# A change to a kernel

A Trainium2 kernel in raw Bass. Each change is traced through the code before it is run; then its result is given, and at the end why.

## The inputs

From the reference program:

~~~python
D_MODEL = 2048
BATCH = 1
SEQ = 256
DEPTH = 1
MEM_LEN = 256
A_HEADS = 6
A_HEAD_DIM = 128
A_KV_RANK = 256
IDX_HEADS = 16
IDX_DIM = 64
TOPK_MAX = 256
Q_BLOCK = 128
B_HEADS = 12
B_KV_HEADS = 2
B_HEAD_DIM = 64
WINDOW = 128
BAND_BLOCK = 128
C_HEADS = 4
C_HEAD_DIM = 128
NUM_BUCKETS = 32
MAX_DISTANCE = 128
EPS = 1e-6
A_WIDTH = A_HEADS * A_HEAD_DIM
B_WIDTH = B_HEADS * B_HEAD_DIM
B_KV_WIDTH = B_KV_HEADS * B_HEAD_DIM
C_WIDTH = C_HEADS * C_HEAD_DIM
N_BRANCH = 3
IN_SIZES = (A_WIDTH, A_KV_RANK, IDX_HEADS * IDX_DIM, IDX_DIM, IDX_HEADS, A_WIDTH,
            B_WIDTH, B_KV_WIDTH, B_KV_WIDTH, B_WIDTH,
            C_WIDTH, C_WIDTH,
            N_BRANCH * D_MODEL)
IN_COLS = sum(IN_SIZES)
N_META = 16
POOL_WIDTH = D_MODEL // 2
POOL_WINDOWS = (2, 4, 8, 16)
N_POOL_GROUPS = len(POOL_WINDOWS)
POOL_GROUP_DIM = POOL_WIDTH // N_POOL_GROUPS
CONV_WIDTH = D_MODEL // 2
CONV_KERNEL = 31
D_FF = 4 * D_MODEL
IN_COLS_2 = POOL_WIDTH + 2 * CONV_WIDTH + 2 * D_MODEL
def setup_inputs(seed=0):
    out = dict(first_inputs(seed))
    for name, value in second_inputs(seed + 1).items():
        if name != "x":
            out[name + "_2"] = value
    return out
def setup_inputs(seed=0):
    import zlib
    import numpy as np
    out = dict(_drawn_inputs(seed))
    spreads = {}
    factors = {'norm_g': 2.907,
     'kv_norm_g': 8.0,
     'idx_k_ln_g': 4.277,
     'idx_k_ln_b': 7.786,
     'q_norm_a': 8.0,
     'k_norm_a': 8.0,
     'q_norm_b': 8.0,
     'k_norm_b': 8.0,
     'sinks_b': 200.0,
     'mem_norm_g': 8.0,
     'q_norm_c': 8.0,
     'k_norm_c': 8.0,
     'gate_bias': 8.0,
     'b_dw_2': 200.0,
     'conv_ln_b_2': 200.0,
     'meta_2': 6.211,
     'g_pre_mix_2': 8.0,
     'pool_scale_2': 8.0,
     'conv_ln_g_2': 64.0,
     'g_post_mix_2': 8.0,
     'g_pre_mlp_2': 8.0,
     'g_post_mlp_2': 8.0}
    for name, (base, spread) in spreads.items():
        noise = np.random.default_rng([zlib.crc32(name.encode()), seed]).standard_normal(out[name].shape)
        drawn = base * np.exp(spread * noise) if base else spread * noise
        out[name] = __import__('jax').numpy.asarray(drawn.astype(out[name].dtype))
    for name, factor in factors.items():
        out[name] = (out[name] * factor).astype(out[name].dtype)
    return out
~~~

## The kernel

This version passes the check below. Parts that the changes do not touch are left out, as marked.

~~~python
import math
from contextlib import ExitStack
import numpy as np
import concourse.bass as bass
from concourse import mybir
F32 = mybir.dt.float32
F32R = mybir.dt.float32r
ALU = mybir.AluOpType
ACT = mybir.ActivationFunctionType
AX = mybir.AxisListType.X
P = 128
D = 2048
KT = D // P
T = 256
META = 16
TM = T + META
A_HEADS, B_HEADS, C_HEADS = 6, 12, 4
IDX_HEADS, IDX_DIM, B_DIM = 16, 64, 64
TOPK = min(256, T // 4)
WINDOW = 128
BUCKETS, MAX_DISTANCE = 32, 128
# ... lines 22 to 26 left out
EPS, LN_EPS = 1e-6, 1e-5
# ... lines 28 to 36 left out
E_AQ, E_CKV, E_IQ = 0, 6, 8
L_AGATE, L_BQ, L_BK, L_BV, L_BGATE, L_CQ, L_CGATE = 0, 6, 12, 13, 14, 20, 24
ROWS0 = [("gate_bias", 48), ("norm_g", 16), ("mem_norm_g", 16), ("g_pre_mix_2", 16), ("g_post_mix_2", 16), ("g_pre_mlp_2", 16)]
ROWS1 = [("g_post_mlp_2", 16), ("pool_scale_2", 8), ("b_dw_2", 8), ("conv_ln_g_2", 8), ("conv_ln_b_2", 8), ("kv_norm_g", 2),
         ("q_norm_a", 1), ("k_norm_a", 1), ("q_norm_c", 1), ("k_norm_c", 1)]
HALF_ROWS = ["q_norm_b", "k_norm_b", "idx_k_ln_g", "idx_k_ln_b"]
DW_ROWS = TAPS * (CONV_W // P)
# ... lines 44 to 47 left out
N0 = sum(n for _, n in ROWS0)
N1 = sum(n for _, n in ROWS1) + len(HALF_ROWS)
PARAM_GROUPS = [(0, N0), (N0, N1), (N0 + N1, DW_ROWS // 2), (N0 + N1 + DW_ROWS // 2, DW_ROWS // 2)]
PARAMS = _at
DVE_TILES = 6
POOL_ORDER = (3, 2, 1, 0)
# ... lines 54 to 69 left out
def repeat(eng, count, unroll, body, chain=None, links=0):
# ... lines 71 to 87 left out
        self.w, self.col0, self.slabs, self.rhs, self.wide, self.cols, self.stride, self.row0 = w, col0, slabs, rhs, wide, cols, stride, row0
# ... lines 89 to 91 left out
        self.steps, self.parts, self.unroll = steps, parts, unroll
# ... lines 93 to 104 left out
def build(nc, A, out):
    ctx = ExitStack()
    with ctx:
        ctx.enter_context(nc.sbuf_tensor("arena", [P, 53200], F32))
        BASE = 16512
        def at(name, kb, shape, dt=F32):
            return nc.alloc_sbuf_tensor_at(name, shape, dt, offset=BASE + int(kb * KB))
        def sem(name):
            return ctx.enter_context(nc.semaphore(name))
# ... lines 114 to 116 left out
        params = at("params", 64, [P, PARAMS])
        ident = at("ident", 66, [P, P])
        ones = at("ones", 66.5, [P, P])
        blocks = at("blocks", 67, [P, P])
        center = at("center", 67.5, [IDX_DIM, P])
        square = at("square", 68, [P, 2, 2 * TM])
        sumsq = at("sumsq", 72.25, [P, 2, TM])
        rstd = at("rstd", 74.5, [P, 2 * T])
        tmp = at("tmp", 76.5, [P, 2, 2 * TM])
        gate = at("gate", 80.75, [P, 2, 2 * TM])
        Z = 85
        hT = at("hT", Z, [P, KT, 2, T], F32R)
        late = at("late", Z + 32, [P, 28, T])
        mem_pair = at("mem_pair", Z + 32, [P, KT, 2, T], F32R)
        mkv = at("mkv", Z + 114, [P, 8, T])
        mem_in = at("mem_in", Z + 64, [P, 2, D])
        x_in = at("x_in", Z + 80, [P, 2, D])
        turned = at("turned", Z + 96, [P, KT, T])
# ... lines 135 to 152 left out
        small = at("small", 65.71875, [P, 72])
# ... lines 154 to 157 left out
        h1 = at("h1", Z, [P, KT, TM])
        uT = at("uT", Z + 17, [P, KT, 2, TM], F32R)
# ... lines 160 to 168 left out
        gate_b = at("gate_b", Z + 102.25, [P, KT, T])
        m_pair = at("m_pair", Z + 17, [P, KT, 2, T], F32R)
        mixed = at("mixed", Z + 52, [P, KT, T])
        u2 = at("u2", Z + 17, [P, KT, 2, T], F32R)
# ... lines 173 to 178 stand in the diff
        relT = at("relT", Z + 2.5, [A_HEADS + B_HEADS, BUCKETS])
        brow = at("brow", Z + 3, [A_HEADS + B_HEADS, 2 * T])
        zrow = at("zrow", Z + 5, [A_HEADS + B_HEADS, 2 * T])
        acc = ctx.enter_context(nc.psum_tensor("acc", [P, 4, 512], F32))
        aux = ctx.enter_context(nc.psum_tensor("aux", [P, 4, 512], F32))
        spill_x = nc.dram_tensor("spill_x", [P, KT, T], F32, kind="Internal").ap()
        NB = A_HEADS + B_HEADS
        bias_dram = nc.dram_tensor("bias_rows", [NB, 2 * T], F32, kind="Internal")
        iw = small[:, 0:32].rearrange("p (t h) -> p t h", t=2)
        negmax = small[:, 32:36].rearrange("p (b t) -> p b t", b=2)
        denom = small[:, 36:40].rearrange("p (b t) -> p b t", b=2)
# ... lines 190 to 195 stand in the diff
        S = {}
        def s(name):
            if name not in S:
                S[name] = sem(name)
            return S[name]
        starts = bucket_starts()
        A = {n: (v[0] if v.shape[0] == 1 else v) for n, v in A.items()}
        def column(name, k=0):
            return params[:, COL[name] + k:COL[name] + k + 1]
        def tiles_of(src, first, n):
            return src[:, first:first + n, :].rearrange("p a t -> p (a t)")
        def norm(src, first, n, mat, inv, group, gain, both=False):
            return (tiles_of(src, first, n), n * T, mat, inv, both, group, COL[gain])
        HEAD_NORMS = [(ikn[:], T, blocks, 1.0 / IDX_DIM, False, ("ikw", 0), COL["idx_k_ln_g"])]
# ... lines 210 to 220 left out
        INDEX_AT = {"early": {21: 0, 22: 2, 25: 4, 26: 6, 29: 8, 30: 10}, "late": {0: 12, 1: 14}}
# ... lines 222 to 224 left out
        HEADS = [("A", h) for h in range(A_HEADS)] + [("C", h) for h in range(C_HEADS)] + [("B", h) for h in range(B_HEADS)]
        HEAD_AT = {"late": {12 + 4 * h: h for h in range(6)},
                   "w_up_a": {4 * h: 6 + h for h in range(11)},
                   "w_up_c": {6 + 4 * h: 17 + h for h in range(5)}}
        META_AT = 8
# ... lines 230 to 236 stand in the diff
            return (0, P) if t == 0 else (P, 3 * P)
        def logits_of(n):
            a, b = (lg, ptb) if HEADS[n][0] == "A" else (lg_bc, ptb_bc)
            width = 4 * P if HEADS[n][0] == "C" else 3 * P
# ... lines 241 to 247 left out
        jobs = {}
# ... lines 249 to 255 left out
        for w, b, slabs, before in (("w_up_a", 0, [3, 3], 0), ("w_up_c", 2, [2, 2], 3), ("w_up_b", 1, [3, 3], 5)):
# ... lines 257 to 276 left out
        for name, job in order:
# ... lines 278 to 305 left out
        def stream(eng, split, name, body=None, chain=None, links=0, beside=None):
# ... lines 307 to 328 left out
        def multiply(pe, job, i, u, beside=None):
            for idx, (p, part, k0, kt, last) in enumerate(job.pieces):
# ... lines 331 to 339 left out
                for j in range(p.cols // P):
                    bk = acc[:, 2 * bank + j, :]
                    for k in range(kt):
# ... lines 343 to 354 left out
                        else:
                            pe.matmul(bk[:, 0:T], low, a, start=False, stop=False, skip_group_check=True)
                            mm = pe.matmul(bk, high, both, start=False, stop=final, skip_group_check=True)
# ... lines 358 to 360 left out
        def group_done(eng, job, i, u, part=0):
            g, bank, last = job.group(i, u, part)
            eng.wait_ge(used, PAIRS + last + 1)
            return acc[:, 2 * bank:2 * bank + 2, :], g
        def folded(name, group):
            return 2 + jobs[name].group0 + group + 1
        def fold(dve, dst, banks):
            return dve.tensor_reduce(dst, banks.rearrange("p j (h t) -> p j t h", h=2), AX, ALU.add)
        block = ctx.enter_context(nc.Block())
        @block.sync
        def _(sp):
# ... lines 372 to 382 stand in the diff
                    sp.dma_start(prow[at_row:at_row + 1, 1, half * 64:half * 64 + 64], A[name].rearrange("(a n) -> a n", a=1)).then_inc(s("params_in"), 16)
                at_row += 1
            taps = A["w_dw_2"].rearrange("t (c n) -> (t c) n", n=P)
            for half in range(2):
# ... lines 387 to 401 stand in the diff
            link = Chain(pool, pool_link)
            link(pool.memset(ones[:], 1.0))
            link(pool.memset(ident[:], 0.0))
            link(pool.affine_select(out=ident[:], in_=ident[:], compare_op=ALU.not_equal, fill=1.0, base=0,
# ... lines 406 to 410 left out
            pool.sem_inc(s("consts"), 1)
            def gather_squares(count, first, width=2 * T, done=0):
                view = sumsq.rearrange("p a t -> p (a t)")[:, 0:width]
                for r in range(count):
                    q = first + r
                    pool.wait_ge(s("squared"), q + 1)
                    if r == 0:
                        pool.tensor_copy(view, square[:, q % 2, 0:width]).then_inc(s("gathered"), 1)
# ... lines 419 to 434 stand in the diff
            pool.dma_start(toep[:], bass.AP(bias_dram, 0, [[1, P], [2 * T, NB], [1, T]])).then_inc(s("toep_in"), 16)
            pool.wait_ge(s("flip_copied"), NB // 2)
            pool.affine_select(out=toep[:], in_=toep[:], compare_op=ALU.is_ge, fill=NEG, base=P,
                               pattern=[[0, NB], [-1, T]], channel_multiplier=1).then_inc(s("toep_masked"), 1)
# ... lines 439 to 469 left out
                def body(i, u):
                    n = steps0 + i
                    pool.wait_ge(s("sig_ready"), n + 1)
                    pool.wait_ge(s("up_ready"), n + 1)
                    d2 = dst[:, bass.ds(i * 2, 2), :].rearrange("p a t -> p (a t)")
                    if add:
                        link(pool.tensor_tensor(gate[:, 1, 0:2 * T], gate[:, 0, 0:2 * T], tmp[:, 1, 0:2 * T], ALU.mult))
                        pool.tensor_tensor(d2, d2, gate[:, 1, 0:2 * T], ALU.add).then_inc(s("merged_step"), 1)
                    else:
                        pool.tensor_tensor(d2, gate[:, 0, 0:2 * T], tmp[:, 1, 0:2 * T], ALU.mult).then_inc(s("merged_step"), 1)
                    if beside:
                        beside(i)
# ... lines 482 to 495 left out
            def add_square(q, parity, first=False):
                pool.wait_ge(s("squared"), q + 1)
                sq = square[:, parity, 0:2 * T].rearrange("p (a t) -> p a t", a=2)
                if first:
                    pool.tensor_copy(sumsq[:, :, META:TM], sq).then_inc(s("gathered"), 1)
                else:
                    pool.wait_ge(s("gathered"), q)
                    pool.tensor_tensor(sumsq[:, :, META:TM], sumsq[:, :, META:TM], sq, ALU.add).then_inc(s("gathered"), 1)
# ... lines 504 to 536 left out
            for q, g in enumerate(POOL_ORDER):
# ... lines 538 to 550 left out
                pool.sem_inc(s("d_ready"), 1)
            conv_taps(8 * TAPS)
            merge("pool_out", m, 24, False)
            for g in range(8):
                pool.wait_ge(s("up_ready"), 32 + g + 1)
                pool.wait_ge(s("gate_b_sig"), g + 1)
                v = tmp[:, g % 2, 0:2 * T]
                link(pool.tensor_tensor(v, v, gate_b[:, 2 * g:2 * g + 2, :].rearrange("p a t -> p (a t)"), ALU.mult))
                d2 = m[:, 2 * g:2 * g + 2, :].rearrange("p a t -> p (a t)")
# ... lines 560 to 565 stand in the diff
            def add_down(q):
                job = jobs[f"w_down{q}"]
                def body(i, u):
                    g = i * job.unroll + u
# ... lines 570 to 617 stand in the diff
                if q is not None:
                    src, width, _, _, _, (job, group), _ = HEAD_NORMS[q]
                    if q == 0:
                        act.wait_ge(s("ik_copied"), 1)
                    act.wait_ge(acc_free, folded(job, group))
                    if q >= 1:
                        act.wait_ge(s("head_stats"), q)
                    act.activation(square[:, 0, 0:width], src, ACT.Square).then_inc(s("head_squared"), 1)
# ... lines 626 to 708 left out
            def square_of(v, parity, q):
                act.wait_ge(s("gathered"), q - 1)
                act.activation(square[:, parity, 0:2 * T].rearrange("p (a t) -> p a t", a=2), v, ACT.Square).then_inc(s("squared"), 1)
# ... lines 712 to 758 left out
            def m_high(g):
                act.wait_ge(s("merged_step"), 32 + g + 1)
                act.activation(m_pair[:, 2 * g:2 * g + 2, 0, :], m[:, 2 * g:2 * g + 2, :], ACT.Copy).then_inc(s("m_high"), 1)
# ... lines 762 to 769 left out
            def sq_mixed(i, u, part):
                g = 2 * i + u
                act.wait_ge(s("mixed"), g + 1)
# ... lines 773 to 794 stand in the diff
                job = jobs[name]
                if beside:
                    for step in range(job.steps):
                        multiply(pe, job, step // job.unroll, step % job.unroll, beside)
                    return
                repeat(pe, job.steps, job.unroll, lambda i, u: multiply(pe, job, i, u))
            def stat(width, gathered):
                pe.wait_ge(s("gathered"), gathered)
                v = sumsq.rearrange("p a t -> p (a t)")
                for a in range(2):
                    mm = pe.matmul(aux[:, 0, 0:width], ones[:], v[:, a * width:(a + 1) * width], start=(a == 0), stop=(a == 1))
                mm.then_inc(s("stats"), 1)
            def stat_wide(width, gathered, lo):
                pe.wait_ge(s("gathered"), gathered)
                for a in range(2):
                    mm = pe.matmul(aux[:, 0, 0:width], ones[:], sumsq[:, a, lo:TM], start=(a == 0), stop=(a == 1))
# ... lines 811 to 838 stand in the diff
                if q is None:
                    return
                _, width, mat, _, both, _, _ = HEAD_NORMS[q]
# ... lines 842 to 844 left out
                if both:
                    for a in range(2):
                        mm = pe.matmul(aux[:, 1, 0:T], mat[:], square[:, 0, a * T:(a + 1) * T], start=(a == 0), stop=(a == 1))
                else:
                    mm = pe.matmul(aux[:, 1, 0:width], mat[:], square[:, 0, 0:width], start=True, stop=True)
                mm.then_inc(s("head_stats"), 1)
            def index_steps(name, n):
                first = stages(INDEX_AT[name], n, 0)
# ... lines 853 to 981 left out
            def layer_norm_sums(n):
                if n == LN_SLAB:
                    pe.wait_ge(s("conv_done"), 1)
                    pe.wait_ge(s("pool_taps"), (8 - DVE_TILES) * TAPS)
                    for k in range(8):
                        mm = pe.matmul(aux[:, 1, 0:T], ones[:], conv[:, k, :], start=(k == 0), stop=(k == 7))
                    mm.then_inc(s("conv_sum"), 1)
                r = n - LN_SLAB - 3
                if 0 <= r < 4:
                    pe.wait_ge(s("conv_sq"), r + 1)
                    for a in range(2):
                        mm = pe.matmul(aux[:, 0, 0:T], ones[:], square[:, r % 2, a * T:(a + 1) * T], start=(r == 0 and a == 0), stop=(r == 3 and a == 1))
                    mm.then_inc(s("conv_squares"), 1)
            products("pool_out", layer_norm_sums)
# ... lines 996 to 1073 stand in the diff
                job = jobs[name]
                def body(i, u, part):
                    banks, _ = group_done(dve, job, i, u)
                    g = i * job.unroll + u
                    ins = fold(dve, dst[:, bass.ds(tile0 + g * 2, 2), :], banks)
                    ins.then_inc(acc_free, 1)
# ... lines 1080 to 1086 stand in the diff
            splitting("ikw", ikw_body)
            def norm_steps(name, n):
                q = stages(NORM_AT[name], n, 1)
                if q is not None:
                    _, width, _, inv, both, _, _ = HEAD_NORMS[q]
# ... lines 1092 to 1095 left out
                    dve.tensor_scalar(rstd[:, 0:w], aux[:, 1, 0:w], inv, EPS, ALU.mult, ALU.add).then_inc(s("head_var"), 1)
# ... lines 1097 to 1099 left out
                src, width, _, _, both, _, gain = HEAD_NORMS[q]
# ... lines 1101 to 1273 left out
            def wo_body(i, u, part):
# ... lines 1275 to 1278 left out
                dve.wait_ge(s("folded"), g + 1)
                dve.sem_inc(acc_free, 1)
            def meta_step(n):
# ... lines 1282 to 1285 left out
                sqm = gate[:, 0, 0:KT * META]
                link(dve.tensor_tensor(sqm.rearrange("p (k t) -> p k t", k=KT), h1[:, :, 0:META], h1[:, :, 0:META], ALU.mult))
                link(dve.memset(sumsq[:, 1, 0:META], 0.0))
                dve.tensor_reduce(sumsq[:, 0, 0:META], sqm.rearrange("p (k t) -> p t k", k=KT), AX, ALU.add).then_inc(s("meta_sums"), 1)
# ... lines 1290 to 1296 stand in the diff
                g = 2 * i + u
                link(dve.tensor_copy(glu[:, 2 * g:2 * g + 2, TAPS - 1 - META:], banks[:, :, 0:TM]))
                dve.sem_inc(s("values_moved"), 1)
                dve.sem_inc(acc_free, 1)
            def gates_body(i, u, part):
                dve.wait_ge(s("glu_sig"), 2 * i + u + 1)
                dve.sem_inc(acc_free, 1)
            def pools_body(i, u, part):
                banks, _ = group_done(dve, jobs["pools"], i, u)
# ... lines 1306 to 1410 left out
            def mixed_body(i, u, part):
                banks, _ = group_done(dve, jobs["w_o_2"], i, u)
                g = 2 * i + u
                fold(dve, mixed[:, bass.ds(2 * g, 2), :], banks).then_inc(s("mixed"), 1)
                dve.wait_ge(s("mixed"), g + 1)
# ... lines 1416 to 1428 stand in the diff
                    banks, _ = group_done(dve, job, i, u)
                    g = i * job.unroll + u
                    v = tmp[:, u, 0:2 * T].rearrange("p (a t) -> p a t", a=2)
                    link(fold(dve, v, banks))
                    dve.sem_inc(acc_free, 1)
                    f = tmp[:, u, 0:2 * T]
                    link(dve.scalar_tensor_tensor(out=f, in0=f, scalar=0.0, in1=f, op0=ALU.max, op1=ALU.mult))
                    hi, lo = f_pair[:, bass.ds(g * 2, 2), 0, :], f_pair[:, bass.ds(g * 2, 2), 1, :]
                    link(dve.tensor_copy(hi, v))
                    dve.tensor_tensor(lo, v, hi.bitcast(F32), ALU.subtract).then_inc(s("f_ready"), 1)
                return body
            def down_body(q):
                job = jobs[f"w_down{q}"]
                def body(i, u, part):
                    banks, _ = group_done(dve, job, i, u)
                    g = i * job.unroll + u
                    dve.wait_ge(s("down_added"), 8 * q + g)
                    fold(dve, tmp[:, u, 0:2 * T].rearrange("p (a t) -> p a t", a=2), banks).then_inc(s("down"), 1)
                    dve.wait_ge(s("down"), 8 * q + g + 1)
                    dve.sem_inc(acc_free, 1)
                return body
            for q in range(4):
# ... lines 1451 to 1461 stand in the diff
          "w_pool_out_2", "w_dw_2", "b_dw_2", "conv_ln_g_2", "conv_ln_b_2", "w_conv_out_2", "w_o_2", "g_post_mix_2",
          "g_pre_mlp_2", "w_up_2", "w_down_2", "g_post_mlp_2"]
def kernel(**inputs):
# ... lines 1465 to 1475 left out
~~~

## The check

Each version is built for the chip and then run in the instruction-level simulator with its race detector on. The run must end, and the outputs must be finite and agree with the reference within bounds. A version can fail by a data race, a semaphore race, a deadlock, NaN or inf, wrong values, a read of memory that it has not written, or a refusal by the build. The simulator fills memory that was never written with NaN and refuses most reads of bytes that still belong to an earlier tile.

## Change 1, to the kernel above

~~~diff
--- before.py
+++ after.py
@@ -173,6 +173,7 @@
         f_pair = at("f_pair", Z + 84, [P, KT, 2, T], F32R)
         y = at("y", Z + 52, [P, KT, T])
         rows_out = at("rows_out", Z + 68, [P, 2, D])
+        rows_h = at("rows_h", Z + 17, [P, 2, D])
         prow = at("prow", Z, [P, 4, P])
         meta_in = at("meta_in", Z + 17, [META, D])
         relb = at("relb", Z + 2, [BUCKETS, A_HEADS + B_HEADS])
@@ -190,6 +191,7 @@
         top8 = small[:, 40:56].rearrange("p (t e) -> p t e", t=2)
         sinks = small[:, 56:68]
         esink = small[:, 68:72].rearrange("p (b t) -> p b t", b=2)
+        inv_ms, out_ms, out_scale = small[:, 0:2], small[:, 2:4], small[:, 4:6]
         landed = [sem(f"landed{s}") for s in range(STAGES)]
         issued, high_done, split_done, used, acc_free = sem("issued"), sem("high_done"), sem("split_done"), sem("used"), sem("acc_free")
         act_link, dve_link, pool_link = sem("act_link"), sem("dve_link"), sem("pool_link")
@@ -230,7 +232,9 @@
         SILU_AT = 48
         def stages(table, n, lag):
             return table.get(n - lag)
-        WIDTHS = [T, T, TM, T, T, T, T]
+        RSTD = [rstd[:, T:2 * T], rstd[:, 0:T], rstd[:, 0:TM], rstd[:, 0:T], rstd[:, 0:T]]
+        X_AT = 0
+        X_NORM_AT = 9
         def head_cols(kind, t):
             if kind == "C":
                 return t * T, (t + 1) * T
@@ -372,11 +376,10 @@
             def rows(name):
                 v = A[name]
                 return v.rearrange("(a n) -> a n", n=P)
-            at_row = 0
             for group, members in enumerate((ROWS0, ROWS1)):
                 at_row = 0
                 for name, n in members:
-                    sp.dma_start(prow[at_row:at_row + n, group, :], rows(name)).then_inc(s("params_in"), 16)
+                    sp.dma_start(prow[at_row:at_row + n, group, :], rows(name)).then_inc(s("params0_in") if group == 0 else s("params_in"), 16)
                     at_row += n
             for name in HALF_ROWS:
                 for half in range(2):
@@ -387,15 +390,13 @@
                 sp.dma_start(prow[0:DW_ROWS // 2, 2 + half, :], taps[half * DW_ROWS // 2:(half + 1) * DW_ROWS // 2, :]).then_inc(s("params_in"), 16)
             sp.dma_start(relb[:], A["rel_bias"]).then_inc(s("params_in"), 16)
             sp.dma_start(sinks, A["sinks_b"].partition_broadcast(P)).then_inc(s("sinks_in"), 16)
-            sp.dma_start(mem_in[:], A["mem"].rearrange("(t p) d -> p t d", p=P)).then_inc(s("mem_in"), 16)
-            sp.dma_start(x_in[:], A["x"].rearrange("(t p) d -> p t d", p=P)).then_inc(s("x_in"), 16)
             for name in names:
                 job = jobs[name]
                 repeat(sp, job.steps, job.unroll, lambda i, u: [load_slab(sp, job, i, u, idx) for idx in range(job.S)])
-            for r in range(4):
-                sp.wait_ge(s("rows_ready"), 2 * r + 2)
-                for t in range(2):
-                    sp.dma_start(out[0, t * P:(t + 1) * P, r * 512:(r + 1) * 512], rows_out[:, t, r * 512:(r + 1) * 512]).then_inc(s("stored"), 16)
+            for e in range(8):
+                r, t = e // 2, e % 2
+                sp.wait_ge(s("rows_ready"), e + 1)
+                sp.dma_start(out[0, t * P:(t + 1) * P, r * 512:(r + 1) * 512], rows_out[:, t, r * 512:(r + 1) * 512]).then_inc(s("stored"), 16)
             sp.wait_ge(s("stored"), 16 * 8)
         @block.gpsimd
         def _(pool):
@@ -419,16 +420,16 @@
                     else:
                         pool.wait_ge(s("gathered"), q)
                         pool.tensor_tensor(view, view, square[:, q % 2, 0:width], ALU.add).then_inc(s("gathered"), 1)
+            gather_squares(8, 0)
             pool.wait_ge(s("bias_rows"), 1)
             pool.dma_start(bias_dram.ap(), brow[:]).then_inc(s("bias_out"), 16)
-            gather_squares(8, 0)
             pool.wait_ge(s("stats"), 1)
             gather_squares(8, 8)
             pool.wait_ge(s("turned_pe"), 16)
             link(pool.memset(flip[:], 0.0))
             pool.affine_select(out=flip[:], in_=flip[:], compare_op=ALU.not_equal, fill=1.0, base=1 - P,
                                pattern=[[1, P]], channel_multiplier=1).then_inc(s("flip_made"), 1)
-            pool.wait_ge(s("turned_done"), 16)
+            pool.wait_ge(s("turned_done"), 8)
             pool.dma_start(spill_x, turned[:]).then_inc(s("x_out"), 16)
             pool.wait_ge(s("bias_out"), 16)
             pool.wait_ge(used, PAIRS + jobs["ikw"].slab0)
@@ -560,6 +561,10 @@
                 pool.tensor_tensor(d2, d2, v, ALU.add).then_inc(s("merged_step"), 1)
             for g in range(8):
                 add_square(24 + g, g % 2, g == 0)
+            for r in range(8):
+                pool.wait_ge(s("h2_part"), r + 1)
+                v = h1[:, 2 * r:2 * r + 2, META:TM]
+                pool.tensor_tensor(v, v, gate[:, r % 2, 0:2 * T].rearrange("p (a t) -> p a t", a=2), ALU.add).then_inc(s("h2"), 1)
             pool.wait_ge(s("stats"), 4)
             for g in range(8):
                 add_square(32 + g, g % 2, g == 0)
@@ -570,48 +575,68 @@
                     pool.wait_ge(s("down"), q * 8 + g + 1)
                     d2 = y[:, bass.ds(g * 2, 2), :].rearrange("p a t -> p (a t)")
                     pool.tensor_tensor(d2, d2, tmp[:, u, 0:2 * T], ALU.add).then_inc(s("down_added"), 1)
-                repeat(pool, job.steps, job.unroll, body)
-            pool.wait_ge(s("h2"), 16)
+                    if q == 3 and g >= 1:
+                        add_square(40 + g - 1, (g - 1) % 2, g == 1)
+                if q < 3:
+                    repeat(pool, job.steps, job.unroll, body)
+                    return
+                pool.wait_ge(s("h2_sums"), 1)
+                for g in range(job.steps):
+                    body(g // 2, g % 2)
+                add_square(47, 1)
+            pool.wait_ge(s("h2"), 8)
+            pool.wait_ge(s("h2_part"), 8)
             pool.memset(y[:], 0.0).then_inc(s("y_zero"), 1)
             pool.wait_ge(s("y_zero"), 1)
             pool.sem_inc(s("down_added"), 1)
             for q in range(4):
                 add_down(q)
-            pool.wait_ge(s("stats"), 5)
-            for g in range(8):
-                add_square(40 + g, g % 2, g == 0)
         @block.scalar
         def _(act):
             def rounding(name, body=None, beside=None):
                 stream(act, round_high, name, body, beside=beside)
             std = [0]
+            for v, dst, name in ((A["mem"], mem_in, "mem_in"), (A["x"], x_in, "x_in")):
+                for c in range(4):
+                    cols = slice(c * 512, (c + 1) * 512)
+                    act.dma_start(dst[:, :, cols], v[:, cols].rearrange("(t p) d -> p t d", p=P)).then_inc(s(name), 16)
             def root():
+                r = RSTD[std[0]]
                 std[0] += 1
                 act.wait_ge(s("variance"), std[0])
-                act.activation(rstd[:, 0:WIDTHS[std[0] - 1]], rstd[:, 0:WIDTHS[std[0] - 1]], ACT.Sqrt).then_inc(s("root"), 1)
-            def high_parts(pair, width, first, sl=slice(None)):
+                act.activation(r, r, ACT.Sqrt).then_inc(s("root"), 1)
+            def high_part(pair, width, first, r):
+                act.wait_ge(s("scaled"), first + r + 1)
+                act.activation(pair[:, 2 * r:2 * r + 2, 0, :], tmp[:, r % 2, 0:2 * width].rearrange("p (a t) -> p a t", a=2),
+                               ACT.Copy).then_inc(s("pair_high"), 1)
+            def high_parts(pair, width, first):
                 for r in range(8):
-                    act.wait_ge(s("scaled"), first + r + 1)
-                    act.activation(pair[:, 2 * r:2 * r + 2, 0, :], tmp[:, r % 2, 0:2 * width].rearrange("p (a t) -> p a t", a=2),
-                                   ACT.Copy).then_inc(s("pair_high"), 1)
-            for e in range(16):
-                act.wait_ge(s("turned_pe"), e + 1)
-                if e == 8:
-                    act.wait_ge(s("pair_ready"), 8)
-                act.activation(turned[:, 2 * (e % 8):2 * (e % 8) + 2, :], aux[:, e % 4, :].rearrange("p (a t) -> p a t", a=2),
-                               ACT.Copy).then_inc(s("turned_done"), 1)
+                    high_part(pair, width, first, r)
+            def square_turned(e):
                 if e >= 2:
                     act.wait_ge(s("gathered"), e - 1)
-                act.activation(square[:, e % 2, 0:2 * T], aux[:, e % 4, :], ACT.Square).then_inc(s("squared"), 1)
-                if e == 7:
-                    root()
-                    high_parts(mem_pair, T, 0)
-                    act.wait_ge(s("stats"), 1)
-            root()
-            high_parts(hT, T, 8)
+                act.activation(square[:, e % 2, 0:2 * T], aux[:, 1 + e % 3, :], ACT.Square).then_inc(s("squared"), 1)
+            for e in range(8):
+                act.wait_ge(s("turned_pe"), e + 1)
+                square_turned(e)
+                high_part(mem_pair, T, 0, e)
             for n in range(PAIRS):
                 round_high(act, jobs["mem_kv"], 0, 0, n)
-            rounding("mem_kv")
+            def beside_mem(n):
+                if n == 1:
+                    root()
+                if 0 <= n - X_AT < 8:
+                    e = n - X_AT
+                    act.wait_ge(s("turned_pe"), 8 + e + 1)
+                    act.activation(turned[:, 2 * e:2 * e + 2, :], aux[:, 1 + (8 + e) % 3, :].rearrange("p (a t) -> p a t", a=2),
+                                   ACT.Copy).then_inc(s("turned_done"), 1)
+                    square_turned(8 + e)
+                if n == X_NORM_AT:
+                    root()
+                if 0 <= n - X_NORM_AT - 1 < 4:
+                    for r in (2 * (n - X_NORM_AT - 1), 2 * (n - X_NORM_AT - 1) + 1):
+                        high_part(hT, T, 8, r)
+            rounding("mem_kv", beside=beside_mem)
             rounding("ikw")
             def norm_steps(name, n):
                 q = stages(NORM_AT[name], n, 0)
@@ -773,22 +798,38 @@
                 square_of(mixed[:, bass.ds(2 * g, 2), :], u, 24 + g)
             rounding("w_o_2", sq_mixed)
             root()
-            for g in range(8):
-                act.wait_ge(s("h2"), 2 * g + 2)
-                square_of(h1[:, 2 * g:2 * g + 2, META:TM], g % 2, 32 + g)
-            root()
-            high_parts(u2, T, 24)
+            for r in range(8):
+                act.wait_ge(s("h2"), r + 1)
+                act.wait_ge(s("pair_ready"), 24 + max(r - 1, 0))
+                for a in range(2):
+                    k = 2 * r + a
+                    act.activation(tmp[:, r % 2, a * T:(a + 1) * T], h1[:, k, META:TM], ACT.Copy, scale=column("g_pre_mlp_2", k)).then_inc(s("mlp_scaled"), 1)
+                act.wait_ge(s("mlp_scaled"), 2 * r + 2)
+                act.activation(u2[:, 2 * r:2 * r + 2, 0, :], tmp[:, r % 2, 0:2 * T].rearrange("p (a t) -> p a t", a=2), ACT.Copy).then_inc(s("pair_high"), 1)
+            def square_residual(n):
+                if n < 8:
+                    square_of(h1[:, 2 * n:2 * n + 2, META:TM], n % 2, 32 + n)
+            def finish_down(g):
+                act.wait_ge(s("down_added"), 1 + 24 + g + 1)
+                square_of(y[:, 2 * g:2 * g + 2, :], g % 2, 40 + g)
+                act.wait_ge(s("squared"), 41 + g)
+                for k in (2 * g, 2 * g + 1):
+                    act.activation(y[:, k, :], y[:, k, :], ACT.Copy, scale=column("g_post_mlp_2", k)).then_inc(s("y_scaled"), 1)
+            def last_down(i, u, part):
+                if 2 * i + u >= 1:
+                    finish_down(2 * i + u - 1)
+            def residual_rows(n):
+                if n % 3 == 0 and n < 24:
+                    e = n // 3
+                    r, t = e // 2, e % 2
+                    act.wait_ge(s("h_turned"), e + 1)
+                    act.activation(rows_h[:, t, r * 512:(r + 1) * 512], aux[:, e % 4, :], ACT.Copy).then_inc(s("h_rows"), 1)
             for q in range(4):
-                rounding(f"w_up{q}")
-                rounding(f"w_down{q}")
-            for g in range(8):
-                act.wait_ge(s("down_added"), 33)
-                square_of(y[:, 2 * g:2 * g + 2, :], g % 2, 40 + g)
-            root()
-            for e in range(8):
-                act.wait_ge(s("out_turned"), e + 1)
-                r, t = e // 2, e % 2
-                act.activation(rows_out[:, t, r * 512:(r + 1) * 512], aux[:, e % 4, :], ACT.Copy).then_inc(s("rows_ready"), 1)
+                rounding(f"w_up{q}", beside=square_residual if q == 0 else None)
+                rounding(f"w_down{q}", last_down if q == 3 else None, residual_rows if q == 3 else None)
+            finish_down(7)
+            act.wait_ge(s("out_var"), 1)
+            act.activation(out_ms, out_ms, ACT.Sqrt).then_inc(s("out_root"), 1)
         @block.tensor
         def _(pe):
             def products(name, beside=None):
@@ -811,28 +852,35 @@
                 mm.then_inc(s("stats"), 1)
             pe.sem_inc(used, PAIRS)
             pe.wait_ge(s("consts"), 1)
-            pe.wait_ge(s("params_in"), 16 * (len(ROWS0) + len(ROWS1) + 2 * len(HALF_ROWS) + 3))
-            for q, (c0, n) in enumerate(PARAM_GROUPS):
-                pe.transpose(aux[:, q, 0:n], prow[0:n, q, :], ident[0:n, 0:n])
-            pe.transpose(aux[0:NB, 1, P:P + BUCKETS], relb[:], ident[0:BUCKETS, 0:BUCKETS]).then_inc(s("params_turned"), 1)
-            pe.wait_ge(s("params_copied"), 5)
-            for e in range(16):
-                src = mem_in if e < 8 else x_in
-                if e == 0:
-                    pe.wait_ge(s("mem_in"), 16)
-                if e == 8:
-                    stat(T, 8)
-                    pe.wait_ge(s("variance"), 1)
-                    pe.wait_ge(s("x_in"), 16)
-                if e >= 4:
-                    pe.wait_ge(s("squared"), e - 3)
+            pe.wait_ge(s("params0_in"), 16 * len(ROWS0))
+            pe.transpose(aux[:, 0, 0:N0], prow[0:N0, 0, :], ident[0:N0, 0:N0]).then_inc(s("params_turned"), 1)
+            def turn(src, name, e):
+                pe.wait_ge(s(name), 16 * ((e % 8) // 2 + 1))
+                if e >= 3:
+                    pe.wait_ge(s("squared"), e - 2)
+                    pe.wait_ge(s("scaled"), min(e - 2, 8))
                 for k in range(2):
                     for t in range(2):
                         kt = 2 * (e % 8) + k
-                        mm = pe.transpose(aux[:, e % 4, (2 * k + t) * P:(2 * k + t + 1) * P], src[:, t, kt * P:(kt + 1) * P], ident[:])
+                        mm = pe.transpose(aux[:, 1 + e % 3, (2 * k + t) * P:(2 * k + t + 1) * P], src[:, t, kt * P:(kt + 1) * P], ident[:])
                 mm.then_inc(s("turned_pe"), 1)
-            stat(T, 16)
-            products("mem_kv")
+            for e in range(8):
+                turn(mem_in, "mem_in", e)
+            def beside_mem(n):
+                if n == 0:
+                    pe.wait_ge(s("params_in"), 16 * (len(ROWS1) + 2 * len(HALF_ROWS) + 3))
+                    pe.wait_ge(s("params_copied"), 1)
+                    for q, (c0, w) in enumerate(PARAM_GROUPS[1:]):
+                        pe.transpose(aux[:, 0, q * P:q * P + w], prow[0:w, 1 + q, :], ident[0:w, 0:w])
+                    pe.transpose(aux[0:NB, 0, 3 * P:3 * P + BUCKETS], relb[:], ident[0:BUCKETS, 0:BUCKETS]).then_inc(s("params_turned"), 1)
+                    pe.wait_ge(s("params_copied"), 5)
+                    stat(T, 8)
+                if 0 <= n - X_AT < 8:
+                    turn(x_in, "x_in", 8 + n - X_AT)
+                if n == X_NORM_AT:
+                    pe.wait_ge(s("variance"), 1)
+                    stat(T, 16)
+            products("mem_kv", beside_mem)
             products("ikw")
             def norm_steps(name, n):
                 q = stages(NORM_AT[name], n, 1)
@@ -996,78 +1044,122 @@
             for name in ("conv_out", "w_o_2"):
                 products(name)
             stat_wide(T, 32, META)
-            pe.wait_ge(s("variance"), 5)
-            stat_wide(T, 40, META)
+            def token_sums(bank, gathered):
+                pe.wait_ge(s("gathered"), gathered)
+                for t in range(2):
+                    for a in range(2):
+                        mm = pe.matmul(bank[:, t:t + 1], sumsq[:, a, META + t * P:META + (t + 1) * P], ones[:, 0:1], start=(a == 0), stop=(a == 1))
+                return mm
+            def residual_rows(n):
+                if n % 3 == 0 and n < 24:
+                    e = n // 3
+                    r, t = e // 2, e % 2
+                    if e >= 4:
+                        pe.wait_ge(s("h_rows"), e - 3)
+                    for k in range(4):
+                        mm = pe.transpose(aux[:, e % 4, k * P:(k + 1) * P], h1[:, 4 * r + k, META + t * P:META + (t + 1) * P], ident[:])
+                    mm.then_inc(s("h_turned"), 1)
             for q in range(4):
                 products(f"w_up{q}")
-                products(f"w_down{q}")
-            stat_wide(T, 48, META)
-            pe.wait_ge(s("variance"), 7)
-            for e in range(8):
+                if q == 0:
+                    pe.wait_ge(s("variance"), 5)
+                    token_sums(aux[:, 0, :], 40).then_inc(s("h2_sums"), 1)
+                products(f"w_down{q}", residual_rows if q == 3 else None)
+            def turn_result(e):
                 r, t = e // 2, e % 2
-                pe.wait_ge(s("final"), 4 * r + 4)
+                pe.wait_ge(s("y_scaled"), 4 * r + 4)
                 if e >= 4:
                     pe.wait_ge(s("rows_ready"), e - 3)
                 for k in range(4):
                     mm = pe.transpose(aux[:, e % 4, k * P:(k + 1) * P], y[:, 4 * r + k, t * P:(t + 1) * P], ident[:])
                 mm.then_inc(s("out_turned"), 1)
+            pe.wait_ge(s("h_rows"), 8)
+            for e in range(4):
+                turn_result(e)
+            pe.wait_ge(acc_free, folded("w_down3", 7))
+            token_sums(acc[:, 0, :], 48).then_inc(s("out_sums"), 1)
+            for e in range(4, 8):
+                turn_result(e)
         @block.vector
         def _(dve):
             link = Chain(dve, dve_link)
             dve.sem_inc(split_done, STAGES)
             dve.sem_inc(acc_free, 2)
             dve.wait_ge(s("params_turned"), 1)
-            for q, (c0, n) in enumerate(PARAM_GROUPS):
-                dve.tensor_copy(params[:, c0:c0 + n], aux[:, q, 0:n]).then_inc(s("params_copied"), 1)
-            link(dve.tensor_copy(relT[:], aux[0:NB, 1, P:P + BUCKETS]))
-            dve.sem_inc(s("params_copied"), 1)
-            dve.wait_ge(s("params_copied"), 5)
-            dve.wait_ge(s("consts"), 1)
-            for b in range(BUCKETS):
-                lo = T - starts[b + 1]
-                hi = T - starts[b] if b else 2 * T
-                mm = dve.tensor_scalar(brow[:, lo:hi], zrow[:, lo:hi], relT[:, b:b + 1], None, ALU.add)
-            mm.then_inc(s("bias_rows"), 1)
-            link(dve.tensor_scalar(center[:, 0:64], ident[0:64, 0:64], 1.0 / IDX_DIM, None, ALU.subtract))
-            dve.sem_inc(s("center"), 1)
-            dve.tensor_scalar(center[:, 64:128], ident[0:64, 0:64], 1.0 / IDX_DIM, None, ALU.subtract).then_inc(s("center"), 1)
+            dve.tensor_copy(params[:, 0:N0], aux[:, 0, 0:N0]).then_inc(s("params_copied"), 1)
+            dve.wait_ge(s("params_copied"), 1)
+            def other_params():
+                dve.wait_ge(s("params_turned"), 2)
+                for q, (c0, n) in enumerate(PARAM_GROUPS[1:]):
+                    dve.tensor_copy(params[:, c0:c0 + n], aux[:, 0, q * P:q * P + n]).then_inc(s("params_copied"), 1)
+                dve.tensor_copy(relT[:], aux[0:NB, 0, 3 * P:3 * P + BUCKETS]).then_inc(s("params_copied"), 1)
+                dve.wait_ge(s("params_copied"), 5)
+                bias_rows()
+            def bias_rows():
+                dve.wait_ge(s("consts"), 1)
+                for b in range(BUCKETS):
+                    lo = T - starts[b + 1]
+                    hi = T - starts[b] if b else 2 * T
+                    mm = dve.tensor_scalar(brow[:, lo:hi], zrow[:, lo:hi], relT[:, b:b + 1], None, ALU.add)
+                mm.then_inc(s("bias_rows"), 1)
+                for half in range(2):
+                    dve.tensor_scalar(center[:, half * 64:half * 64 + 64], ident[0:64, 0:64], 1.0 / IDX_DIM, None, ALU.subtract).then_inc(s("center"), 1)
             stat_n = [0]
-            def inverse_std(width, inv_d, eps, src=None):
-                q = stat_n[0]
+            def variance(width, inv_d, eps, src=None):
+                r = RSTD[stat_n[0]]
                 stat_n[0] += 1
                 if src is None:
                     dve.wait_ge(s("stats"), src_stats[0] + 1)
                     src_stats[0] += 1
                     src = aux[:, 0, 0:width]
-                r = rstd[:, 0:width]
                 dve.tensor_scalar(r, src, inv_d, eps, ALU.mult, ALU.add).then_inc(s("variance"), 1)
-                dve.wait_ge(s("root"), q + 1)
+            def inverse_root():
+                r = RSTD[stat_n[0] - 1]
+                dve.wait_ge(s("root"), stat_n[0])
                 link(dve.reciprocal(r, r))
+            def inverse_std(width, inv_d, eps, src=None):
+                variance(width, inv_d, eps, src)
+                inverse_root()
             src_stats = [0]
-            def normalize(src, pair, width, gain, first):
-                def low(r):
-                    dve.wait_ge(s("pair_high"), first + r + 1)
-                    dve.tensor_tensor(pair[:, 2 * r:2 * r + 2, 1, :], tmp[:, r % 2, 0:2 * width].rearrange("p (a t) -> p a t", a=2),
-                                      pair[:, 2 * r:2 * r + 2, 0, :].bitcast(F32), ALU.subtract).then_inc(s("pair_ready"), 1)
+            def low_part(pair, width, first, r):
+                dve.wait_ge(s("pair_high"), first + r + 1)
+                dve.tensor_tensor(pair[:, 2 * r:2 * r + 2, 1, :], tmp[:, r % 2, 0:2 * width].rearrange("p (a t) -> p a t", a=2),
+                                  pair[:, 2 * r:2 * r + 2, 0, :].bitcast(F32), ALU.subtract).then_inc(s("pair_ready"), 1)
+            def scale_tiles(src, width, gain, first, r, by=None):
+                dve.wait_ge(s("pair_ready"), first + max(r - 1, 0))
+                for a in range(2):
+                    k = 2 * r + a
+                    dst = tmp[:, r % 2, a * width:(a + 1) * width]
+                    if by is None:
+                        ins = dve.tensor_scalar(dst, src(k), column(gain, k), None, ALU.mult)
+                    else:
+                        ins = dve.scalar_tensor_tensor(out=dst, in0=src(k), scalar=column(gain, k), in1=by, op0=ALU.mult, op1=ALU.mult)
+                    if a == 0:
+                        ins.then_inc(s("scaled_half"), 1)
+                    else:
+                        dve.wait_ge(s("scaled_half"), first + r + 1)
+                        ins.then_inc(s("scaled"), 1)
+            def normalize(src, pair, width, gain, first, by):
                 for r in range(8):
-                    dve.wait_ge(s("pair_ready"), first + max(r - 1, 0))
-                    for a in range(2):
-                        k = 2 * r + a
-                        ins = dve.scalar_tensor_tensor(out=tmp[:, r % 2, a * width:(a + 1) * width], in0=src(k), scalar=column(gain, k),
-                                                       in1=rstd[:, 0:width], op0=ALU.mult, op1=ALU.mult)
-                        if a == 0:
-                            ins.then_inc(s("scaled_half"), 1)
-                        else:
-                            dve.wait_ge(s("scaled_half"), first + r + 1)
-                            ins.then_inc(s("scaled"), 1)
+                    scale_tiles(src, width, gain, first, r, by)
                     if r >= 1:
-                        low(r - 1)
-                low(7)
-            inverse_std(T, 1.0 / D, EPS)
-            normalize(lambda k: turned[:, k, :], mem_pair, T, "mem_norm_g", 0)
-            inverse_std(T, 1.0 / D, EPS)
-            dve.wait_ge(s("bias_out"), 16)
-            normalize(lambda k: turned[:, k, :], hT, T, "norm_g", 8)
+                        low_part(pair, width, first, r - 1)
+                low_part(pair, width, first, 7)
+            for e in range(8):
+                dve.wait_ge(s("turned_pe"), e + 1)
+                if e >= 2:
+                    dve.wait_ge(s("pair_ready"), e - 1)
+                for a in range(2):
+                    ins = dve.tensor_scalar(tmp[:, e % 2, a * T:(a + 1) * T], aux[:, 1 + e % 3, a * T:(a + 1) * T],
+                                            column("mem_norm_g", 2 * e + a), None, ALU.mult)
+                    if a == 0:
+                        ins.then_inc(s("scaled_half"), 1)
+                    else:
+                        dve.wait_ge(s("scaled_half"), e + 1)
+                        ins.then_inc(s("scaled"), 1)
+                if e >= 1:
+                    low_part(mem_pair, T, 0, e - 1)
+            low_part(mem_pair, T, 0, 7)
             def splitting(name, body, links=0, beside=None):
                 stream(dve, subtract_low, name, body, link, links, beside)
             def fold_into(name, dst, tile0=0, done=None):
@@ -1080,7 +1172,30 @@
                 return body
             for n in range(PAIRS):
                 subtract_low(dve, jobs["mem_kv"], 0, 0, n)
-            splitting("mem_kv", fold_into("mem_kv", mkv))
+            def mem_kv_body(i, u, part):
+                banks, _ = group_done(dve, jobs["mem_kv"], i, u)
+                g = 2 * i + u
+                link(fold(dve, mkv[:, 2 * g:2 * g + 2, :], banks))
+                for k in (2 * g, 2 * g + 1):
+                    link(dve.tensor_tensor(mkv[:, k, :], mkv[:, k, :], rstd[:, T:2 * T], ALU.mult))
+                dve.sem_inc(acc_free, 1)
+            def beside_mem(n):
+                if n == 0:
+                    other_params()
+                    variance(T, 1.0 / D, EPS)
+                if n == 1:
+                    inverse_root()
+                if n == X_NORM_AT:
+                    inverse_std(T, 1.0 / D, EPS)
+                    dve.wait_ge(s("bias_out"), 16)
+                if 0 <= n - X_NORM_AT - 1 < 4:
+                    for r in (2 * (n - X_NORM_AT - 1), 2 * (n - X_NORM_AT - 1) + 1):
+                        scale_tiles(lambda k: turned[:, k, :], T, "norm_g", 8, r, rstd[:, 0:T])
+                        if r >= 1:
+                            low_part(hT, T, 8, r - 1)
+                if n == X_NORM_AT + 5:
+                    low_part(hT, T, 8, 7)
+            splitting("mem_kv", mem_kv_body, beside=beside_mem)
             def ikw_body(i, u, part):
                 banks, _ = group_done(dve, jobs["ikw"], i, u)
                 dve.tensor_reduce(ikw[:], banks[:, 0, :].rearrange("p (h t) -> p t h", h=2), AX, ALU.add).then_inc(acc_free, 1)
@@ -1290,7 +1405,7 @@
             splitting("w_o", wo_body, beside=meta_step)
             dve.wait_ge(s("residual"), 2 + 8)
             inverse_std(TM, 1.0 / D, EPS)
-            normalize(lambda k: h1[:, k, :], uT, TM, "g_pre_mix_2", 16)
+            normalize(lambda k: h1[:, k, :], uT, TM, "g_pre_mix_2", 16, rstd[:, 0:TM])
             link(dve.memset(glu[:, :, 0:TAPS - 1 - META], 0.0))
             def values_body(i, u, part):
                 banks, _ = group_done(dve, jobs["values"], i, u)
@@ -1416,13 +1531,22 @@
                 dve.sem_inc(acc_free, 1)
             splitting("w_o_2", mixed_body)
             inverse_std(T, 1.0 / D, EPS)
-            for k in range(KT):
-                v = tmp[:, k % 2, 0:T]
-                link(dve.scalar_tensor_tensor(out=v, in0=mixed[:, k, :], scalar=column("g_post_mix_2", k), in1=rstd[:, 0:T], op0=ALU.mult, op1=ALU.mult))
-                dve.tensor_tensor(h1[:, k, META:TM], h1[:, k, META:TM], v, ALU.add).then_inc(s("h2"), 1)
-            inverse_std(T, 1.0 / D, EPS)
-            dve.wait_ge(s("h2"), 16)
-            normalize(lambda k: h1[:, k, META:TM], u2, T, "g_pre_mlp_2", 24)
+            for r in range(8):
+                if r >= 2:
+                    dve.wait_ge(s("h2"), r - 1)
+                for a in range(2):
+                    k = 2 * r + a
+                    ins = dve.scalar_tensor_tensor(out=gate[:, r % 2, a * T:(a + 1) * T], in0=mixed[:, k, :], scalar=column("g_post_mix_2", k),
+                                                   in1=rstd[:, 0:T], op0=ALU.mult, op1=ALU.mult)
+                    if a == 0:
+                        ins.then_inc(s("h2_half"), 1)
+                    else:
+                        dve.wait_ge(s("h2_half"), r + 1)
+                        ins.then_inc(s("h2_part"), 1)
+                if r >= 2:
+                    low_part(u2, T, 24, r - 2)
+            low_part(u2, T, 24, 6)
+            low_part(u2, T, 24, 7)
             def up_body(q):
                 job = jobs[f"w_up{q}"]
                 def body(i, u, part):
@@ -1451,11 +1575,24 @@
                 splitting(f"w_up{q}", up_body(q), 3)
                 splitting(f"w_down{q}", down_body(q))
                 dve.wait_ge(s("down_added"), 1 + 8 * q + 8)
-            inverse_std(T, 1.0 / D, EPS)
-            for k in range(KT):
-                v = tmp[:, k % 2, 0:T]
-                link(dve.scalar_tensor_tensor(out=v, in0=y[:, k, :], scalar=column("g_post_mlp_2", k), in1=rstd[:, 0:T], op0=ALU.mult, op1=ALU.mult))
-                dve.tensor_tensor(y[:, k, :], h1[:, k, META:TM], v, ALU.add).then_inc(s("final"), 1)
+                if q == 0:
+                    dve.wait_ge(s("h2_sums"), 1)
+                    link(dve.tensor_scalar(inv_ms, aux[:, 0, 0:2], 1.0 / D, EPS, ALU.mult, ALU.add))
+                    link(dve.reciprocal(inv_ms, inv_ms))
+            dve.wait_ge(s("out_sums"), 1)
+            link(dve.tensor_scalar(out_ms, acc[:, 0, 0:2], 1.0 / D, None, ALU.mult))
+            link(dve.tensor_tensor(out_ms, out_ms, inv_ms, ALU.mult))
+            link(dve.tensor_tensor(out_ms, out_ms, inv_ms, ALU.mult))
+            dve.tensor_scalar(out_ms, out_ms, EPS, None, ALU.add).then_inc(s("out_var"), 1)
+            dve.wait_ge(s("out_root"), 1)
+            link(dve.reciprocal(out_ms, out_ms))
+            link(dve.tensor_tensor(out_scale, out_ms, inv_ms, ALU.mult))
+            for e in range(8):
+                r, t = e // 2, e % 2
+                cols = slice(r * 512, (r + 1) * 512)
+                dve.wait_ge(s("out_turned"), e + 1)
+                dve.scalar_tensor_tensor(out=rows_out[:, t, cols], in0=aux[:, e % 4, :], scalar=out_scale[:, t:t + 1], in1=rows_h[:, t, cols],
+                                         op0=ALU.mult, op1=ALU.add).then_inc(s("rows_ready"), 1)
 _NAMES = ["x", "mem", "norm_g", "w_in", "kv_norm_g", "w_kv_up", "idx_k_ln_g", "idx_k_ln_b", "q_norm_a", "k_norm_a",
           "q_norm_b", "k_norm_b", "sinks_b", "mem_norm_g", "w_mem_kv", "q_norm_c", "k_norm_c", "w_up_a", "w_up_b",
           "w_up_c", "gate_bias", "w_o", "rel_bias", "meta_2", "g_pre_mix_2", "w_in_2", "w_pool_grp_2", "pool_scale_2",
~~~

### Trace

1. The hunks in diff order.
 - New `rows_h` at Z+17 (16 KiB), `inv_ms/out_ms/out_scale` in `small[:, 0:6]`, and the list `RSTD`.
 - Sync queue: `params0_in` is split from `params_in`, the `mem_in`/`x_in` loads leave, and stores go per 512-column piece.
 - Pool: the gather precedes the bias DMA, `turned_done` is awaited at 8, and the `h2` add and the squares of w_down3 move in.
 - Scalar: eight column-sliced loads on `mem_in`/`x_in`, mem squares straight from `aux`, x work beside `mem_kv`, and new MLP scaling.
 - Tensor: banks `1 + e % 3`, params in bank 0, `token_sums`, residual transposes.
 - Vector: params in two parts, mem gain from PSUM, `mem_kv_body` scaling, `h2_part`, and the final row scaling.

2. Space. `h1` is 16*272*4 = 17408 B, so it ends at Z+17 where `rows_h` starts, and `rows_h` ends at Z+33 inside `u2` (Z+17 to Z+49). Is `u2` still read? ACT writes `rows_h` after `h_turned`, set by transposes issued in w_down3 after all w_up3 matmuls. The Trainium skill's TensorE page has matmuls complete in program order, so `u2` is free. `small[:, 0:6]` overlies `iw`, an earlier phase's data.

3. Params. `params0_in` is awaited at 16*6, its whole total. `params_in` is awaited at 16*(10+8+3) = 336; issued are 10 + 8 + 2 taps + 1 `relb` = 21 DMAs, again the whole. In bank 0 the pieces are 58, 124 and 124 wide at 0, 128 and 256, with `relT` at 384 to 416. PE waits `params_copied` 5 before `stat` reuses the bank. Closed.

4. Bank reuse in `turn`. e=3 waits `squared` 1 and `scaled` 1, freeing bank 1 of e=0. e=8 uses bank 3, last used by e=5, and waits `squared` 6 and `scaled` 6. e=11 waits `squared` 9; ACT copies `turned` before squaring. PE writes are covered.

5. Two readers of those banks. At e=0 ACT squares `aux[:, 1, :]` after `turned_pe` 1, and DVE's `tensor_scalar` reads `aux[:, 1, a * T:(a + 1) * T]` after the same value. ACT's next wait, `scaled`, stands behind its square, so nothing orders these two reads. The Trainium skill's PSUM page says reads against reads by two engines in one bank and quadrant also collide on silicon. As an unordered pair of reads with no writer this is not an ordinary data race. It remains a possible B.

6. The loads. `for c in range(4)` issues four DMAs to `mem_in`, each `.then_inc(s(name), 16)`, with no wait between. The consumer has `pe.wait_ge(s(name), 16 * ((e % 8) // 2 + 1))`: 16 for e=0 and 1, 32 for e=2 and 3, 48, then 64. Does 16 mean that c=0 landed? All four are in flight on one semaphore. Partial increments from c=1, c=2 or c=3 can make up 16 while part of c=0 is missing. The Trainium skill's DMA page says exactly this: two DMAs in flight sharing a semaphore let the lower wait pass early, and completion is not FIFO per issuing engine. Only 64 is sound. `x_in` has the same shape, awaited at 16 in `turn(x_in, "x_in", 8)`. No other printed wait orders the individual loads with the transposes. The suspicion stands.

7. mem_kv interleave. At n=0 PE makes the other params, does `stat(T, 8)` and turns e=8. Pool gathers eight, then waits `bias_rows`, which DVE gives in its n=0. ACT at n=0 waits `turned_pe` 9, which PE gives at n=0; slabs were rounded ahead for `PAIRS`. At n=1 ACT roots `rstd[:, T:2*T]` and DVE inverts it; x uses `rstd[:, 0:T]`. For e=10 ACT waits `gathered` 9, given by pool after `stats` 1. No cycle shows. The body of `stream` is left out.

8. Residual and u2. DVE at r=2 waits `h2` 1 before reusing `gate[:, 0]`. ACT at r=2 waits `pair_ready` 25, so tmp slot 0 has been consumed. At r=7 it waits 30. `low_part(u2, T, 24, r - 2)` waits `pair_high` 25 to 32. `y` overlies `mixed`; pool's memset waits `h2_part` 8. These hold.

9. MLP algebra. The skipped rstd enters squared through relu squared, so `inv_ms` = 1/(ms+eps) scales y, and `out_scale` = inv_ms/sqrt(ms(y)*inv_ms^2+eps). That is right. `token_sums` closes each one-column group before opening the next.

10. The end. In w_down3 at g=1 pool adds, then waits `squared` 41; ACT's `finish_down(0)` gives it after `down_added` 26, given by pool's g=0 add (1+24+1). PE issues `out_sums` before `turn_result(4)`, which needs `rows_ready` 1. DVE reads `rows_h` after `out_turned`, which follows `h_rows` 8. No loop.

11. Weighing. The arithmetic and the late hand-offs hold. The first accesses of the run carry the fault: from the first transpose, `mem_in` is awaited at a count that any mix of four outstanding DMAs can reach, on every schedule. The two-engine reads in step 5 come just after and are less surely reported. A checker treating one queue's DMAs as ordered would let step 6 through. The forecast is a semaphore race on `mem_in`.

Verdict before the run: it fails with a semaphore race (chance of passing: 35 in 100).

### Result

The version failed with a semaphore race.

~~~text
SemaphoreRace: PE (I-6479) waits for semaphore $165 mem_in >= 16, which can be met by Activation (I-3563) (incremented it to 16) and also by Activation (I-3566) (incremented it to 64): on hardware the wait may pass after either.
~~~

## Trying a fix

Step 6 found it: the PE wait for `mem_in` >= 16 can be met by Activation I-3563 or I-3566, since four loads in flight share $165. The repair must give each column load its own count, for `x_in` as well.

~~~diff
--- before.py
+++ after.py
@@ -600,5 +600,5 @@
                 for c in range(4):
                     cols = slice(c * 512, (c + 1) * 512)
-                    act.dma_start(dst[:, :, cols], v[:, cols].rearrange("(t p) d -> p t d", p=P)).then_inc(s(name), 16)
+                    act.dma_start(dst[:, :, cols], v[:, cols].rearrange("(t p) d -> p t d", p=P)).then_inc(s(f"{name}{c}"), 16)
             def root():
                 r = RSTD[std[0]]
@@ -856,5 +856,5 @@
             pe.transpose(aux[:, 0, 0:N0], prow[0:N0, 0, :], ident[0:N0, 0:N0]).then_inc(s("params_turned"), 1)
             def turn(src, name, e):
-                pe.wait_ge(s(name), 16 * ((e % 8) // 2 + 1))
+                pe.wait_ge(s(f"{name}{(e % 8) // 2}"), 16)
                 if e >= 3:
                     pe.wait_ge(s("squared"), e - 2)
~~~

Elements e and e+1 of a pair read exactly the 512 columns of one load, and 16 is now the whole total of that load's semaphore, so no other DMA can meet the wait. Six more semaphores are needed in all, which could exceed the supply if left-out lines use many. A second fault may show later, for instance in the `aux` banks that two engines read, but the counts traced in the hand-offs hold. Chance of passing: 76 in 100.

The patched version failed with a data race.

~~~text
PsumBankConflict: PSUM bank conflict (core 0): Activation READ(aux) and the earlier DVE READ(aux) both use PSUM bank 5, partitions 0-31, and nothing orders them: the earlier instruction is DVE instruction #3 and engine Activation is only synchronized with DVE instructions through #0. Two engines may not access one 2048-byte PSUM bank within the same 32-partition quadrant at the same time, reads included and whether or not their bytes overlap (here partitions 0-127 on DVE and 0-127 on Activation): the bank is one single-ported RAM per partition and the hardware does not arbitrate. On trn2 the NEFF runs to completion and NRT reports TRAINIUM_NC_ERROR_TYPE_PSUM_COLLISION (NRT_EXEC_COMPLETED_WITH_ERR, code 1004), a colliding read can return corrupted data and a colliding Activation or DVE write is mostly dropped; measured for every pairing of a PE write, an Activation read or write and a DVE read or write in one block, clean across quadrants and across banks. Order the two with a semaphore wait, or put them on different banks. (neuron-cc's scheduler fences such pairs, in a pass concourse
~~~

### A second try, on top of the first

The first fault is gone; it hid another, which step 5 had noted. `aux` follows the four banks of `acc`, so bank 5 is `aux[:, 1, :]`, filled at e=0. After `turned_pe` 1, Activation squares that bank in `square_turned(0)`, while the earlier DVE READ is `dve.tensor_scalar(tmp[:, e % 2, a * T:(a + 1) * T], aux[:, 1 + e % 3, a * T:(a + 1) * T],`. Both await only PE; the ACT wait for `scaled` stands behind the square. The change moved the gain read onto the bank that ACT squares. The repair must order the two reads for every e below 8: DVE awaits `squared` e + 1. The reverse wait would hold the square behind DVE. In the x half only ACT reads these banks, for `turned` and for the square.

~~~diff
--- before.py
+++ after.py
@@ -1148,4 +1148,5 @@
             for e in range(8):
                 dve.wait_ge(s("turned_pe"), e + 1)
+                dve.wait_ge(s("squared"), e + 1)
                 if e >= 2:
                     dve.wait_ge(s("pair_ready"), e - 1)
~~~

Each square now precedes the DVE read of its bank, and PE refills a bank only after `squared` of its last user, and after its `scaled` too where that user is one of the e below 8. No cycle arises: the square of e needs only `turned_pe` and `gathered` e - 1, Pool gathers without DVE here, and `high_part` of e comes after the square. The count of semaphores does not change. The remaining risk is a third fault later in the long change that these two hid. Chance of passing: 77 in 100.

The patched version passed the check.

The patched version passed, though it was not run on a chip. The patch cures both faults and keeps the early start on each column piece; it gives up the overlap of the two reads of one bank. "needs only `turned_pe` and `gathered` e - 1" is false: in the ACT queue the square of e also stands behind `high_part` of e - 1, which needs `scaled` e. DVE gives that earlier, so no cycle arises.

## Why change 1 failed

A DMA adds its 16 in pieces as its engines finish, so a later load can fill the count while part of the first is still missing. The Trainium skill's DMA page gives the rule: one semaphore per in-flight slot, since completion is not FIFO per issuing engine. Before the change one DMA filled each of `mem_in` and `x_in`, so 16 meant that everything had landed.

The second rule is on the skill's PSUM page: two engines may not access one bank in one 32-partition quadrant at the same time, reads included. Before the change DVE took the gain's input from `turned` in SBUF, and only ACT read the transposed input tiles in `aux`.

On a chip. The DMA page reports stale data observed on trn2 when in-flight DMAs shared a semaphore, so PE could transpose bytes not yet landed. This kernel on a chip: not run.

The trace in hindsight. The forecast was right, and step 6 decided it with the true cause. Step 11 slips in "from the first transpose, `mem_in` is awaited": the first transpose reads `prow` behind `params0_in`, and `mem_in` is awaited from the first call of `turn`. The result settles its doubt whether one queue's DMAs would count as ordered: they did not. Step 8 gives `low_part(u2, T, 24, r - 2)` the waits `pair_high` 25 to 32: that call ends at 30, and the two calls after the loop wait for 31 and 32.

Step 5 named the second fault, and left open whether the check would report it. The run of the first try did, as a data race, once the semaphore race was gone. Either fault alone would have made the version fail. In the patched version DVE waits for ACT's square, and the pass bears step 5 out. Step 7 left `stream` open, as its body is left out; the pass shows no deadlock there.

To carry over. When one load is split into several DMAs so that consumers can start on the first piece, check that no wait asks for a partial count of a semaphore that they share while they can be in flight together. In that case the full total, or one semaphore per piece, shows that a piece has landed. When a second engine starts to read a PSUM bank in the same 32-partition quadrant, order it against the first reader as well as against the writer.
